# A change to a kernel

A Trainium2 kernel in Tile for eight cores. Each change is traced through the code before it is run; then its result is given, and at the end why.

## The inputs

From the reference program:

~~~python
D_MODEL = 1024
BATCH = 1
SEQ = 512
DEPTH = 2
CHUNK = 64
N_EVEN = (DEPTH + 1) // 2
N_ODD = DEPTH // 2
RMS_EPS = 1e-6
ROPE_THETA = 10000.0
DN_HEADS = 4
DN_DK = 128
DN_DV = 128
DN_CONV = 4
DN_QK = DN_HEADS * DN_DK
DN_V = DN_HEADS * DN_DV
DIFF_HEADS = 4
DIFF_HD = 64
DIFF_QK = DIFF_HEADS * 2 * DIFF_HD
DIFF_V = DIFF_HEADS * 2 * DIFF_HD
Q_BLOCK = 128
IN0_SPLITS = (3 * DN_QK if DN_QK == DN_V else 2 * DN_QK + DN_V, DN_HEADS, DN_HEADS, DN_V, DIFF_QK, DIFF_QK, DIFF_V)
IN0_WIDTH = sum(IN0_SPLITS)
MIX0_OUT = DN_V + DIFF_V
CA_HEADS = 16
CA_HD = D_MODEL // CA_HEADS
CA_LEFT_CHUNKS = 8
REL_CLIP = 256
D_FF = 2816
FFN_CONV = 3
kernel_name = "hybrid_deltanet_diffattn_chunkband_convffn"
_drawn_inputs = setup_float32
def setup_float32(seed: int = 0) -> dict:
    key = jax.random.key(0)
    ks = iter(jax.random.split(key, 40))
    def nrm(shape, scale):
        return jax.random.normal(next(ks), shape, jnp.float32) * scale
    def gain(shape):
        return 1.0 + nrm(shape, 0.02)
    dt = jnp.exp(jax.random.uniform(next(ks), (N_EVEN, DN_HEADS), jnp.float32, math.log(1e-3), math.log(1e-1)))
    return {
        "x": nrm((BATCH, SEQ, D_MODEL), 1.0),
        "even_norm_mix": gain((N_EVEN, D_MODEL)),
        "even_w_in": nrm((N_EVEN, D_MODEL, IN0_WIDTH), D_MODEL ** -0.5),
        "even_dn_conv": nrm((N_EVEN, DN_CONV, 2 * DN_QK + DN_V), DN_CONV ** -0.5),
        "even_dn_A_log": jnp.log(jax.random.uniform(next(ks), (N_EVEN, DN_HEADS), jnp.float32, 1.0, 16.0)),
        "even_dn_dt_bias": dt + jnp.log(-jnp.expm1(-dt)),
        "even_dn_norm": gain((N_EVEN, DN_DV)),
        "even_diff_lambda": nrm((N_EVEN, 4, DIFF_HD), 0.1),
        "even_diff_subln": gain((N_EVEN, 2 * DIFF_HD)),
        "even_w_out": nrm((N_EVEN, MIX0_OUT, D_MODEL), MIX0_OUT ** -0.5),
        "odd_norm_mix": gain((N_ODD, D_MODEL)),
        "odd_w_qkv": nrm((N_ODD, D_MODEL, 3 * CA_HEADS * CA_HD), D_MODEL ** -0.5),
        "odd_rel_bias": nrm((N_ODD, CA_HEADS, 2 * REL_CLIP + 1), 0.2),
        "odd_w_out": nrm((N_ODD, CA_HEADS * CA_HD, D_MODEL), (CA_HEADS * CA_HD) ** -0.5),
        "ffn_norm": gain((DEPTH, D_MODEL)),
        "ffn_w_in": nrm((DEPTH, D_MODEL, 2 * D_FF), D_MODEL ** -0.5),
        "ffn_conv_w": nrm((DEPTH, FFN_CONV, D_FF), FFN_CONV ** -0.5),
        "ffn_conv_b": nrm((DEPTH, D_FF), 0.01),
        "ffn_w_out": nrm((DEPTH, D_FF, D_MODEL), D_FF ** -0.5),
        "final_norm": gain((D_MODEL,)),
    }
def setup_float32(seed=0):
    import zlib
    import numpy as np
    out = dict(_drawn_inputs(seed))
    spreads = {}
    factors = {'even_dn_norm': 6.875,
     'even_diff_subln': 4.756,
     'odd_norm_mix': 8.0,
     'odd_rel_bias': 3.428,
     'ffn_norm': 3.089,
     'ffn_conv_b': 8.0,
     'final_norm': 2.828}
    for name, (base, spread) in spreads.items():
        noise = np.random.default_rng([zlib.crc32(name.encode()), seed]).standard_normal(out[name].shape)
        drawn = base * np.exp(spread * noise) if base else spread * noise
        out[name] = __import__('jax').numpy.asarray(drawn.astype(out[name].dtype))
    for name, factor in factors.items():
        out[name] = (out[name] * factor).astype(out[name].dtype)
    return out
def setup_inputs():
    return {k: jnp.asarray(v).astype(jnp.bfloat16) for k, v in setup_float32(0).items()}
~~~

## The kernel

This version passes the check below. Parts that the changes do not touch are left out, as marked.

~~~python
import contextlib
import math
import numpy as np
import ml_dtypes
import concourse.bass as bass
from concourse import mybir
ALLC = ("core_a", "core_b", "hbm")
F32 = mybir.dt.float32
BF = mybir.dt.bfloat16
HF = mybir.dt.float16
I32 = mybir.dt.int32
AF = mybir.ActivationFunctionType
ALU = mybir.AluOpType
AX = mybir.AxisListType
EPS = 1e-6
NEG = -1.0e30
GROUPS = [list(range(8))]
NP = 2
T = 512 // NP
TT = T // 128
KC = (128, 128, 96)
LAM_INIT = 0.8 - 0.6 * math.exp(-0.3 * 0)
def input_shard_spec():
    return {
        "even_w_out": (None, None, ALLC),
        "odd_w_out": (None, None, ALLC),
        "odd_rel_bias": (None, ALLC, None),
        "odd_norm_mix": (None, ALLC),
        "ffn_norm": (None, ALLC),
        "final_norm": (ALLC,),
        "ffn_conv_w": (None, None, ALLC),
        "ffn_conv_b": (None, ALLC),
        "ffn_w_out": (None, ALLC, None),
    }
CB = {}
def _consts():
    eye = np.eye(128, dtype=np.float32)
    parts = [("ident", eye), ("ones", np.ones((128, 128), np.float32))]
    j = np.arange(128)[:, None]
    i = np.arange(128)[None, :]
    same = (j // 64) == (i // 64)
    parts.append(("flip", eye[::-1].copy()))
    rot = np.zeros((128, 128), np.float32)
    for m in range(128):
        if (m % 64) < 32:
            rot[m + 32, m] = -1.0
        else:
            rot[m - 32, m] = 1.0
    parts.append(("rot", rot))
    parts.append(("strict", (same & (j < i)).astype(np.float32)))
    parts.append(("tri", (same & (j <= i)).astype(np.float32)))
    parts.append(("d4", ((j // 4 == i // 4) & (j < i)).astype(np.float32)))
    for b in (4, 8, 16, 32):
        parts.append((f"lv{b}", ((j // (2 * b) == i // (2 * b)) & (j % (2 * b) < b) & (i % (2 * b) >= b)).astype(np.float32)))
    parts.append(("amask", np.where((j < 64) & (i >= 64), NEG, 0.0).astype(np.float32)))
    o = 0
    for n, a in parts:
        CB[n] = (o, a.shape[1])
        o += a.shape[1]
    return np.concatenate([a for _, a in parts], axis=1).astype(ml_dtypes.bfloat16)
def _rope():
    inv = 1.0 / (10000.0 ** (np.arange(0, 64, 2, dtype=np.float32) / 64.0))
    ang = inv[np.arange(128) % 32][:, None] * np.arange(512, dtype=np.float32)[None, :]
    return np.concatenate([np.cos(ang), np.sin(ang)], axis=1).astype(np.float16)
def kernel(tc, ins, outs):
# ... lines 66 to 69 left out
    with (
        tc.sbuf_pool(name="sb", bufs=1) as sb,
        tc.sbuf_pool(name="wk", bufs=2) as wk,
        tc.psum_pool(name="pp", bufs=8) as pp,
        contextlib.ExitStack() as ctxs,
    ):
        _body(tc, nc, ins, out, cdram, cb_np.shape[1], sb, wk, pp, ctxs)
def _body(tc, nc, ins, out, cdram, CN, sb, wk, pp, ctxs):
    V, S, G, PE = nc.vector, nc.scalar, nc.gpsimd, nc.tensor
# ... lines 79 to 81 left out
    def ps(shape=(128, 512), dt=F32):
        return pp.tile(list(shape), dt, name="ps", tag="ps")
    cb = sb.tile([128, CN], BF, name="cb")
    S.dma_start(out=cb[:, 0:256], in_=cdram[:, 0:256])
    def C(n, a=0, b=None):
        o, w = CB[n]
        return cb[:, o + a : o + (w if b is None else b)]
    cs = z0.tile([128, 1024], HF, name="cs")
    csd = nc.inline_tensor(_rope(), name="kcs")
    x_sb = [z0.tile([128, 1024], BF, name=f"x{t}") for t in range(4)]
# ... lines 92 to 96 left out
    for j in range(3):
        w = z0.tile([128, 8, 128], BF, name=f"w0_{j}")
        nc.sync.dma_start(out=w[:], in_=wv0[:, :, bass.ds(woff + j * 512, 128)])
        W0.append(w)
    h4 = pid % 4
    wg = z0.tile([128, 8, 128], BF, name="w0_g")
    wab = z0.tile([128, 8, 64], BF, name="wab")
# ... lines 104 to 107 left out
    rows = z0.tile([64, 128], BF, name="rows")
    V.memset(rows[:], 0.0)
    S.dma_start(out=rows[0:8, :], in_=ins["even_norm_mix"][0].rearrange("(a p) -> a p", p=128))
    S.dma_start(out=rows[8:10, :], in_=ins["ffn_norm"][:, :])
    S.dma_start(out=rows[10:11, :], in_=ins["odd_norm_mix"][:, :])
    S.dma_start(out=rows[11:12, :], in_=ins["final_norm"][:].unsqueeze(0))
    S.dma_start(out=rows[12:13, :], in_=ins["even_dn_norm"][:, :])
    S.dma_start(out=rows[13:14, :], in_=ins["even_diff_subln"][:, :])
    for j in range(3):
        nc.sync.dma_start(out=rows[14 + 4 * j : 18 + 4 * j, :], in_=ins["even_dn_conv"][0][:, bass.ds(h4 * 128 + 512 * j, 128)])
    R_CW, R_CB = 26, 44
    for m, kc in enumerate(KC):
        S.dma_start(out=rows[R_CW + 6 * m : R_CW + 6 * m + 6, 0:kc], in_=ins["ffn_conv_w"].rearrange("l k c -> (l k) c")[:, m * 128 : m * 128 + kc])
        S.dma_start(out=rows[R_CB + 2 * m : R_CB + 2 * m + 2, 0:kc], in_=ins["ffn_conv_b"][:, m * 128 : m * 128 + kc])
    S.dma_start(out=cb[:, 256:CN], in_=cdram[:, 256:CN])
    S.dma_start(out=cs[:], in_=csd[:, :])
    alog = z0.tile([128, 2], BF, name="alog")
    nc.sync.dma_start(out=alog[:, 0:1], in_=ins["even_dn_A_log"][0:1, bass.ds(h4, 1)].to_broadcast([128, 1]))
    nc.sync.dma_start(out=alog[:, 1:2], in_=ins["even_dn_dt_bias"][0:1, bass.ds(h4, 1)].to_broadcast([128, 1]))
    lamt = z0.tile([128, 256], BF, name="lamt")
    S.dma_start(out=lamt[:], in_=ins["even_diff_lambda"].rearrange("a b c -> a (b c)").to_broadcast([128, 256]))
    xo = z0.tile([128, 4, 128], BF, name="xo")
    nc.sync.dma_start(out=xo[:], in_=ins["x"][0].rearrange("(t p) d -> p t d", p=128)[:, :, bass.ds(pid * 128, 128)])
    wo0 = sb.tile([128, 8, 128], BF, name="wo0")
    nc.sync.dma_start(out=wo0[:], in_=ins["even_w_out"][0].rearrange("(kt p) c -> p kt c", p=128))
    WF, WD = [], []
    def load_ffn(l):
        w = sb.tile([128, 8, 2, 352], BF, name=f"wf{l}")
        src = ins["ffn_w_in"][l].rearrange("(kt p) c -> p kt c", p=128)
        for a in range(2):
            nc.sync.dma_start(out=w[:, :, a, :], in_=src[:, :, bass.ds(pid * 352 + a * 2816, 352)])
        d = sb.tile([128, 3, 1024], BF, name=f"wd{l}")
        nc.sync.dma_start(out=d[:, 0:2, :], in_=ins["ffn_w_out"][l][0:256].rearrange("(m p) c -> p m c", p=128))
        nc.sync.dma_start(out=d[0:96, 2, :], in_=ins["ffn_w_out"][l][256:352])
        WF.append(w)
        WD.append(d)
    load_ffn(0)
    W1 = []
    wv1 = ins["odd_w_qkv"][0].rearrange("(kt p) c -> p kt c", p=128)
    for j in range(3):
        w = sb.tile([128, 8, 128], BF, name=f"w1_{j}")
        nc.sync.dma_start(out=w[:], in_=wv1[:, :, bass.ds(pid * 128 + j * 1024, 128)])
        W1.append(w)
    scr = nc.dram_tensor("rbext", [2, 769], BF)
    nc.sync.dma_start(out=scr[:, 256:769], in_=ins["odd_rel_bias"][0])
    for h in range(2):
        nc.sync.dma_start(out=scr[h, 0:256].unsqueeze(1), in_=ins["odd_rel_bias"][0][h : h + 1, 0:1].to_broadcast([256, 1]))
    U = sb.tile([128, 2, 512], BF, name="U")
    for h in range(2):
        src = bass.AP(scr, h * 769 + 1, [[1, 128], [1, 512]])
        nc.sync.dma_start(out=U[:, h, :], in_=src)
    wo1 = sb.tile([128, 8, 128], BF, name="wo1")
    nc.sync.dma_start(out=wo1[:], in_=ins["odd_w_out"][0].rearrange("(kt p) c -> p kt c", p=128))
    load_ffn(1)
    ident = C("ident")
    idf = sb.tile([128, 128], F32, name="idf")
    V.tensor_copy(idf[:], ident)
    idh = sb.tile([128, 128], HF, name="idh")
    V.tensor_copy(idh[:], ident)
    onesf = sb.tile([128, 128], F32, name="onesf")
    V.memset(onesf[:], 1.0)
    pr = ps((128, 64), BF)
# ... lines 170 to 175 stand in the diff
        a = wk.tile([128, n], F32, name=name + "a", tag="nwa")
        y = wk.tile([128, n], F32, name=name + "y", tag="nwy")
        t = wk.tile([128, n], F32, name=name + "t", tag="nwt")
        V.tensor_scalar(a[:], v, scale, eps, op0=ALU.mult, op1=ALU.add)
        V.tensor_scalar(t[:].bitcast(I32), a[:].bitcast(I32), 1, None, op0=ALU.logical_shift_right)
        V.tensor_scalar(y[:].bitcast(I32), t[:].bitcast(I32), -1, 0x5F3759DF, op0=ALU.mult, op1=ALU.add)
        r = sb.tile([128, n], F32, name=name)
        for it in range(2):
            o = r if it == 1 else y
            V.tensor_tensor(t[:], y[:], y[:], op=ALU.mult)
            V.scalar_tensor_tensor(t[:], t[:], -0.5, a[:], op0=ALU.mult, op1=ALU.mult)
            V.scalar_tensor_tensor(o[:], t[:], 1.5, y[:], op0=ALU.add, op1=ALU.mult)
        return r
    def bcast(colt, n, o, psum=None):
        p_ = ps()
        for t in range(n):
            PE.matmul(p_[:, t * 128 : (t + 1) * 128], lhsT=colt[:, t : t + 1].to_broadcast([128, 128]), rhs=idf[:], start=True, stop=True)
        S.activation(o, p_[:, 0 : n * 128], AF.Copy)
    ssq = z0.tile([128, 4], F32, name="ssq")
    junk = z0.tile([128, 1024], BF, name="junk")
    for t in range(4):
        S.activation(junk[:], x_sb[t][:], AF.Square, accum_out=ssq[:, t : t + 1])
    xT = [z0.tile([128, 512], HF, name=f"xT{k}") for k in range(8)]
    for k in range(8):
        p_ = ps((128, 512), BF)
        for t in range(4):
            PE.transpose(p_[:, t * 128 : (t + 1) * 128], x_sb[t][:, k * 128 : (k + 1) * 128], ident)
        if k % 2 == 0:
            S.activation(xT[k][:], p_[:], AF.Copy, scale=col[:, k : k + 1])
        else:
            V.tensor_scalar(xT[k][:], p_[:], col[:, k : k + 1], None, op0=ALU.mult)
    r0 = newton(ssq[:], 4, 1.0 / 1024, EPS, "r0")
    rb0 = z0.tile([128, 512], F32, name="rb0")
    bcast(r0, 4, rb0[:])
    xres = []
    p_ = ps((128, 512), BF)
    for t in range(4):
        PE.transpose(p_[:, t * 128 : (t + 1) * 128], xo[:, t, :], ident)
    for p in range(NP):
        xr = sb.tile([128, T], F32, name=f"xr0_{p}")
        V.tensor_copy(xr[:], p_[:, p * T : (p + 1) * T])
        xres.append(xr)
    P0 = []
    for j in range(2):
        p_ = ps()
        for k in range(8):
            PE.matmul(p_[:], lhsT=W0[j][:, k, :], rhs=xT[k][:], start=(k == 0), stop=(k == 7))
        pre = z0.tile([128, 516], HF, name=f"pre{j}")
        V.memset(pre[:, 0:4], 0.0)
        V.tensor_tensor(pre[:, 4:516], p_[:], rb0[:], op=ALU.mult)
        P0.append(pre)
    oT = [sb.tile([128, T], HF, name=f"oT{p}") for p in range(NP)]
    def silu2(o, z, n=512):
        th = wk.tile([128, 512], HF, name="th", tag="th")
        S.activation(th[:, 0:n], z, AF.Tanh, scale=0.5)
        V.scalar_tensor_tensor(o, th[:, 0:n], 1.0, z, op0=ALU.add, op1=ALU.mult)
# ... lines 232 to 238 stand in the diff
        pre = z0.tile([128, 516], HF, name="pre2")
        V.memset(pre[:, 0:4], 0.0)
        V.tensor_tensor(pre[:, 4:516], p_[:], rb0[:], op=ALU.mult)
        P0.append(pre)
        pab = ps()
        for k in range(8):
            PE.matmul(pab[0:64, :], lhsT=wab[:, k, :], rhs=xT[k][:], start=(k == 0), stop=(k == 7))
        ab = z0.tile([64, 512], F32, name="ab")
        V.tensor_tensor(ab[:], pab[0:64, :], rb0[0:64, :], op=ALU.mult)
        z = z0.tile([1, 512], F32, name="z")
        e1 = z0.tile([1, 512], F32, name="e1")
        af = z0.tile([128, 2], F32, name="af")
        V.tensor_copy(af[:], alog[:])
        V.tensor_scalar(z[:], ab[0:1, :], af[0:1, 1:2], None, op0=ALU.add)
        S.activation(e1[:], z[:], AF.Abs)
        S.activation(e1[:], e1[:], AF.Exp, scale=-1.0)
        ea = z0.tile([1, 1], F32, name="ea")
        S.activation(ea[:], af[0:1, 0:1], AF.Exp)
        S.activation(e1[:], e1[:], AF.Ln, bias=1.0)
        V.scalar_tensor_tensor(z[:], z[:], 0.0, e1[:], op0=ALU.max, op1=ALU.add)
        V.tensor_scalar(z[:], z[:], ea[:], -1.0, op0=ALU.mult, op1=ALU.mult)
        rs = z0.tile([1, 512], F32, name="rs")
        G.memset(rs[:], 1.0)
        G.memset(rs[:].rearrange("p (c i) -> p c i", i=64)[:, :, 0:1], 0.0)
        gc = z0.tile([1, 512], F32, name="gc")
        V.tensor_tensor_scan(gc[:], rs[:], z[:], 0.0, op0=ALU.mult, op1=ALU.add)
        beta = z0.tile([64, 512], F32, name="beta")
        S.activation(beta[32:33, :], ab[32:33, :], AF.Tanh, scale=0.5)
        V.tensor_scalar(beta[32:33, :], beta[32:33, :], 1.0, 0.5, op0=ALU.add, op1=ALU.mult)
        pg = ps()
        PE.matmul(pg[:], lhsT=onesf[0:1, :], rhs=gc[:], start=True, stop=True)
        GB = z0.tile([128, 512], F32, name="GB")
        V.tensor_copy(GB[:], pg[:])
        pb = ps()
        PE.matmul(pb[:], lhsT=onesf[32:33, :], rhs=beta[32:33, :], start=True, stop=True)
        BB = z0.tile([128, 4, 128], HF, name="BB")
        V.tensor_tensor(BB[:], pb[:].rearrange("p (t i) -> p t i", t=4), C("strict").unsqueeze(1).to_broadcast([128, 4, 128]), op=ALU.mult)
        pc, pc2 = ps(), ps()
        for t in range(4):
            PE.matmul(pc[:, t : t + 1], lhsT=gc[:, t * 128 : (t + 1) * 128], rhs=onesf[0:1, 0:1], start=True, stop=True)
            PE.matmul(pc2[:, t : t + 1], lhsT=beta[32:33, t * 128 : (t + 1) * 128], rhs=onesf[32:33, 0:1], start=True, stop=True)
        gb = z0.tile([128, 8], F32, name="gb")
        V.tensor_copy(gb[:, 0:4], pc[:, 0:4])
        V.tensor_copy(gb[:, 4:8], pc2[:, 0:4])
        glc = z0.tile([128, 4], F32, name="glc")
        GBv = GB[:].rearrange("p (t c i) -> p t c i", t=4, c=2)
# ... lines 285 to 287 left out
        V.tensor_tensor(kdc[:], glc[:], gb[:, 0:4], op=ALU.subtract)
        S.activation(kdc[:], kdc[:], AF.Exp)
        bg = z0.tile([128, 4], F32, name="bg")
        S.activation(bg[:], gb[:, 0:4], AF.Exp)
        V.tensor_tensor(bg[:], bg[:], gb[:, 4:8], op=ALU.mult)
        hbt = sb.tile([128, 4], F32, name="hbt")
        V.tensor_scalar(hbt[:], gb[:, 4:8], 0.5, None, op0=ALU.mult)
        glb = z0.tile([128, 8], F32, name="glb")
        S.activation(glb[:], GB[:].rearrange("p (c i) -> p c i", i=64)[:, :, 63], AF.Exp)
        eg = z0.tile([128, 512], HF, name="eg")
        S.activation(eg[:], GB[:], AF.Exp)
        DT = z0.tile([128, 4, 128], F32, name="DT")
        for t in range(4):
            V.tensor_scalar(DT[:, t, :], GB[:, t * 128 : (t + 1) * 128], gb[:, t : t + 1], 0.0, op0=ALU.subtract, op1=ALU.min)
        S.activation(DT[:], DT[:], AF.Exp)
        y = []
        for j in range(3):
            pcv = ps()
            for a in range(4):
                PE.matmul(pcv[:], lhsT=dg[:, 4 * j + a, :], rhs=P0[j][:, 1 + a : 513 + a], start=(a == 0), stop=(a == 3))
            yj = z0.tile([128, 512], HF, name=f"y{j}")
            silu2(yj[:], pcv[:])
            y.append(yj)
        pn = ps()
        for j in range(2):
            sq = wk.tile([128, 512], BF, name="sq", tag="sq")
            S.activation(sq[:], y[j][:], AF.Square)
            for t in range(4):
                PE.matmul(pn[:, 4 * j + t : 4 * j + t + 1], lhsT=sq[:, t * 128 : (t + 1) * 128], rhs=C("ones", 0, 1), start=True, stop=True)
        rqk = newton(pn[:, 0:8], 8, 1.0, 4.0 * EPS, "rqk")
        V.tensor_scalar(rqk[:, 0:4], rqk[:, 0:4], 128.0**-0.5, None, op0=ALU.mult)
        qk = []
        for j in range(2):
            bct = wk.tile([128, 512], F32, name="bct", tag="bct")
# ... lines 322 to 324 left out
            qk.append(n_)
# ... lines 326 to 329 left out
        pv = ps((128, 512), HF)
        pk = ps((128, 512), HF)
        for t in range(4):
            PE.transpose(pv[:, t * 128 : (t + 1) * 128], y[2][:, t * 128 : (t + 1) * 128], idh[:])
            PE.transpose(pk[:, t * 128 : (t + 1) * 128], kT[:, t * 128 : (t + 1) * 128], idh[:])
        for t in range(4):
            sl = slice(t * 128, (t + 1) * 128)
            V.tensor_scalar(vb[:, t, :], pv[:, sl], hbt[:, t : t + 1], None, op0=ALU.mult)
            V.tensor_scalar(kbg[:, t, :], pk[:, sl], bg[:, t : t + 1], None, op0=ALU.mult)
            S.activation(kd[:, t, :], pk[:, sl], AF.Copy, scale=kdc[:, t : t + 1])
        pkk, pqk = ps(), ps()
        for t in range(4):
            sl = slice(t * 128, (t + 1) * 128)
# ... lines 343 to 345 left out
        bc4 = lambda a: a.unsqueeze(1).to_broadcast([128, 4, 128])
# ... lines 347 to 353 left out
        G.tensor_tensor(qkT[:], tmp2[:], bc4(C("tri")), op=ALU.mult)
        lev = []
        for b in (4, 8, 16, 32):
            m_ = z0.tile([128, 4, 128], HF, name=f"L{b}")
            G.tensor_tensor(m_[:], NT[:], bc4(C(f"lv{b}")), op=ALU.mult)
            lev.append(m_)
        DTr = z0.tile([128, 4, 128], HF, name="DTr")
        V.tensor_tensor(DTr[:], NT[:], bc4(C("d4")), op=ALU.mult)
        pD = ps((128, 512), HF)
        for t in range(4):
            PE.transpose(pD[:, t * 128 : (t + 1) * 128], DTr[:, t, :], idh[:])
        Dn = z0.tile([128, 4, 128], HF, name="Dn")
        S.activation(Dn[:], v4(pD[:]), AF.Copy)
        ImD = z0.tile([128, 4, 128], HF, name="ImD")
        ImDT = z0.tile([128, 4, 128], HF, name="ImDT")
        V.tensor_tensor(ImD[:], bc4(ident), v4(pD[:]), op=ALU.subtract)
        V.tensor_tensor(ImDT[:], bc4(ident), DTr[:], op=ALU.subtract)
# ... lines 371 to 374 left out
        S.activation(D2T[:], v4(pd2[:]), AF.Copy)
        px, pxt = ps(), ps()
        for t in range(4):
            sl = slice(t * 128, (t + 1) * 128)
            PE.matmul(px[:, sl], lhsT=D2T[:, t, :], rhs=ImD[:, t, :], start=True, stop=True)
            PE.matmul(pxt[:, sl], lhsT=ImD[:, t, :], rhs=D2T[:, t, :], start=True, stop=True)
        X = z0.tile([128, 4, 128], HF, name="X0")
        XT = z0.tile([128, 4, 128], HF, name="XT0")
        V.tensor_tensor(X[:], ImD[:], v4(px[:]), op=ALU.add)
        V.tensor_tensor(XT[:], ImDT[:], v4(pxt[:]), op=ALU.add)
        for n, L in enumerate(lev):
            pt = ps()
            for t in range(4):
                PE.matmul(pt[:, t * 128 : (t + 1) * 128], lhsT=L[:, t, :], rhs=X[:, t, :], start=True, stop=True)
            tn = z0.tile([128, 4, 128], HF, name=f"tn{n}")
            S.activation(tn[:], v4(pt[:]), AF.Copy)
# ... lines 391 to 394 left out
            for t in range(4):
                sl = slice(t * 128, (t + 1) * 128)
# ... lines 397 to 399 left out
            if not last:
                Xn = z0.tile([128, 4, 128], HF, name=f"X{n+1}")
                V.tensor_tensor(Xn[:], X[:], v4(px[:]), op=ALU.subtract)
                X = Xn
# ... lines 404 to 407 left out
        for t in range(4):
            sl = slice(t * 128, (t + 1) * 128)
# ... lines 410 to 414 left out
        S.activation(u[:], v4(pu[:]), AF.Copy)
        An = z0.tile([128, 8, 128], HF, name="An")
        for half in range(2):
            pA = ps()
            for c4 in range(4):
                t, o = c4, half * 64
                PE.matmul(pA[:, c4 * 128 : (c4 + 1) * 128], lhsT=w[o : o + 64, t, :], rhs=kd[o : o + 64, t, :], start=True, stop=True)
            S.activation(An[:].rearrange("p (t c) m -> p c t m", c=2)[:, half], v4(pA[:]), AF.Copy, scale=-1.0)
# ... lines 423 to 430 left out
        for t in range(4):
            po = ps((128, 128))
            for cc in range(2):
                c, o = 2 * t + cc, cc * 64
                PE.matmul(po[:, o : o + 64], lhsT=u[:, t, :], rhs=qkT[:, t, o : o + 64], start=True, stop=(Sp is None))
                if Sp is not None:
                    PE.matmul(po[:, o : o + 64], lhsT=Sp[:], rhs=Qp[:, c * 64 : c * 64 + 64], start=False, stop=True)
                if c < 7:
                    pS = ps((128, 128))
                    PE.matmul(pS[:], lhsT=kd[o : o + 64, t, :], rhs=u[o : o + 64, t, :], start=True, stop=(Sp is None))
                    if Sp is not None:
                        PE.matmul(pS[:], lhsT=An[:, c, :], rhs=Sp[:], start=False, stop=True)
                    Sn = z0.tile([128, 128], HF, name=f"S{c}")
                    if Sp is None:
                        V.tensor_copy(Sn[:], pS[:])
                    else:
                        V.scalar_tensor_tensor(Sn[:], Sp[:], glb[:, c : c + 1], pS[:], op0=ALU.mult, op1=ALU.add)
                    Sp = Sn
            ot = ofull[:, t * 128 : (t + 1) * 128]
            S.activation(ot, po[:], AF.Copy)
# ... lines 451 to 458 left out
        G.tensor_scalar(gw[:], col[:, 12:13], 0.5, None, op0=ALU.mult)
        for p in range(NP):
            finish(p, gw, gs)
    ofull = z0.tile([128, 512], F32, name="ofull")
    def finish(p, gcol, gate):
        sq = wk.tile([128, 512], BF, name="sq", tag="sq")
        of = ofull[:, p * T : (p + 1) * T]
        S.activation(sq[:, 0:T], of, AF.Square)
        pn = ps()
        for t in range(TT):
            PE.matmul(pn[:, t : t + 1], lhsT=sq[:, t * 128 : (t + 1) * 128], rhs=C("ones", 0, 1), start=True, stop=True)
        ro = newton(pn[:, 0:TT], TT, 1.0 / 128, EPS, f"ro{p}_{0 if gate is None else 1}")
        bct = wk.tile([128, 512], F32, name="bct", tag="bct")
        bcast(ro, TT, bct[:, 0:T])
        if gate is None:
            V.scalar_tensor_tensor(oT[p][:], of, gcol, bct[:, 0:T], op0=ALU.mult, op1=ALU.mult)
        else:
            t_ = wk.tile([128, 512], F32, name="fin", tag="fin")
            V.scalar_tensor_tensor(t_[:, 0:T], of, gcol[:], bct[:, 0:T], op0=ALU.mult, op1=ALU.mult)
            V.tensor_tensor(oT[p][:], t_[:, 0:T], gate[:, p * T : (p + 1) * T], op=ALU.mult)
    def diff():
        vt = z0.tile([128, 4, 128], HF, name="vt")
        p_ = ps()
# ... lines 482 to 487 left out
        for j in range(2):
            pr_ = ps()
            PE.matmul(pr_[:], lhsT=C("rot"), rhs=P0[j][:, 4:516], start=True, stop=True)
            a_ = wk.tile([128, 512], F32, name="ra", tag="ra")
            b_ = wk.tile([128, 512], F32, name="rb", tag="rb")
            V.scalar_tensor_tensor(a_[:], P0[j][:, 4:516], 0.125 if j == 0 else 1.0, cs[:, 0:512], op0=ALU.mult, op1=ALU.mult)
            V.scalar_tensor_tensor(b_[:], pr_[:], 0.125 if j == 0 else 1.0, cs[:, 512:1024], op0=ALU.mult, op1=ALU.mult)
            r_ = z0.tile([128, 512], HF, name=f"rope{j}")
            V.tensor_tensor(r_[:], a_[:], b_[:], op=ALU.add)
            rp.append(r_)
# ... lines 498 to 500 left out
        ls = z0.tile([128, 2], F32, name="ls")
        V.tensor_reduce(ls[:], lp[:], axis=AX.X, op=ALU.add)
        S.activation(ls[:], ls[:], AF.Exp)
        lam = z0.tile([128, 1], F32, name="lam")
        V.scalar_tensor_tensor(lam[:], ls[:, 0:1], LAM_INIT, ls[:, 1:2], op0=ALU.add, op1=ALU.subtract)
        sw = z0.tile([128, 1], F32, name="sw")
        V.tensor_scalar(sw[:], col[:, 13:14], 1.0 - LAM_INIT, None, op0=ALU.mult)
        for t in range(4):
            L = (t + 1) * 128
            Pm, rc = [], []
            for m in range(2):
                p_ = ps()
                PE.matmul(p_[:, 0:L], lhsT=rp[0][m * 64 : m * 64 + 64, t * 128 : L], rhs=rp[1][m * 64 : m * 64 + 64, 0:L], start=True, stop=False)
                PE.matmul(p_[:, L - 128 : L], lhsT=ident, rhs=C("amask"), start=False, stop=True)
                nm = wk.tile([128, 1], F32, name="nm", tag="nm")
                V.reduce_max(nm[:], p_[:, 0:L], axis=AX.X, negate=True)
                P_ = wk.tile([128, 512], HF, name="P", tag=f"P{m}")
                sm = wk.tile([128, 1], F32, name="sm", tag="sm")
                S.activation(P_[:, 0:L], p_[:, 0:L], AF.Exp, bias=nm[:], accum_out=sm[:])
                r_ = wk.tile([128, 1], F32, name="rc", tag=f"rc{m}")
                V.reciprocal(r_[:], sm[:])
                Pm.append(P_)
                rc.append(r_)
            V.tensor_scalar(rc[1][:], rc[1][:], lam[:], None, op0=ALU.mult)
            V.tensor_scalar(Pm[1][:, 0:L], Pm[1][:, 0:L], rc[1][:], None, op0=ALU.mult)
            A = wk.tile([128, 512], HF, name="A", tag="A")
            V.scalar_tensor_tensor(A[:, 0:L], Pm[0][:, 0:L], rc[0][:], Pm[1][:, 0:L], op0=ALU.mult, op1=ALU.subtract)
            attn_out(A, t, [(vt, 0, 128)], ofull[:, t * 128 : L])
        for p in range(NP):
            finish(p, sw[:], None)
    def attn_out(A, t, vals, dst):
        n = t + 1
        pt = ps((128, 512), HF)
        for b in range(n):
            PE.transpose(pt[:, b * 128 : (b + 1) * 128], A[:, b * 128 : (b + 1) * 128], idh[:])
        AT = wk.tile([128, 512], HF, name="AT", tag="AT")
        S.activation(AT[:, 0 : n * 128], pt[:, 0 : n * 128], AF.Copy)
        (vt_, lo, hi) = vals[0]
        po = ps((128, 128))
        for b in range(n):
            PE.matmul(po[:], lhsT=vt_[:, b, lo:hi], rhs=AT[:, b * 128 : (b + 1) * 128], start=(b == 0), stop=(b == n - 1))
        V.tensor_copy(dst, po[:])
    pidc = nc.partition_id()
    with tc.If(pidc < 4) as cmp:
        deltanet()
    with cmp.Else():
# ... lines 547 to 710 stand in the diff
~~~

## The check

Each version is built for the chip and then run in the instruction-level simulator with its race detector on. The run must end, and the outputs must be finite and agree with the reference within bounds. A version can fail by a data race, a semaphore race, a deadlock, NaN or inf, wrong values, a read of memory that it has not written, or a refusal by the build. The simulator fills memory that was never written with NaN and refuses most reads of bytes that still belong to an earlier tile. Tile gives a tile its slot at its first write; tiles of one tag take their slots in the order in which the code first writes them, while other ready work may be reordered; a deadlock over slots is found when the kernel is built.

## Change 1, to the kernel above

~~~diff
--- before.py
+++ after.py
@@ -170,6 +170,14 @@
     PE.transpose(pr[:], rows[:], ident[0:64, 0:64])
     col = sb.tile([128, 64], F32, name="col")
     V.tensor_copy(col[:], pr[:])
+    DG = []
+    for l in range(2):
+        d = sb.tile([128, 9, 128], BF, name=f"fdg{l}")
+        for m in range(3):
+            for a in range(3):
+                r_ = R_CW + 6 * m + 3 * l + a
+                V.tensor_scalar(d[:, 3 * m + a, :], ident, col[:, r_ : r_ + 1], None, op0=ALU.mult)
+        DG.append(d)
     hb = sb.tile([128, 6], F32, name="hb")
     G.tensor_scalar(hb[:], col[:, R_CB : R_CB + 6], 0.5, None, op0=ALU.mult)
     def newton(v, n, scale, eps, name, pool=None):
@@ -232,7 +240,7 @@
     def deltanet():
         dg = z0.tile([128, 12, 128], BF, name="dg")
         for a in range(12):
-            G.tensor_scalar(dg[:, a, :], ident, col[:, 14 + a : 15 + a], None, op0=ALU.mult)
+            V.tensor_scalar(dg[:, a, :], ident, col[:, 14 + a : 15 + a], None, op0=ALU.mult)
         p_ = ps()
         for k in range(8):
             PE.matmul(p_[:], lhsT=W0[2][:, k, :], rhs=xT[k][:], start=(k == 0), stop=(k == 7))
@@ -547,164 +555,296 @@
         diff()
     z0cm.__exit__(None, None, None)
     z1 = ctxs.enter_context(tc.sbuf_pool(name="z1", bufs=1, reuse_waits="tile"))
-    def gather(src, dst, tag):
-        with tc.collective(replica_groups=GROUPS, shared_outs=[d[:] for d in dst], sems=len(dst)) as cc:
-            inc = [cc.remote_dma_broadcast_einops(d[:], s_[:], remote_sem=cc.sems[i], repeat="R p f -> S p R f") for i, (d, s_) in enumerate(zip(dst, src))]
-            for i, d in enumerate(dst):
-                cc.wait_inc(cc.sems[i], inc[i], acquire=[d[:]])
-    def a2a(src, dst):
-        with tc.collective(replica_groups=GROUPS, shared_outs=[dst[:]], sems=1) as cc:
-            inc = cc.remote_dma_broadcast_einops(dst[:], src[:], remote_sem=cc.sems[0], rearrange="R p S f -> S p R f")
-            cc.wait_inc(cc.sems[0], inc, acquire=[dst[:]])
-    def outproj(src, wts, p, tag, gi):
-        ag = z1.tile([128, 8, T], HF, name=f"ago{tag}_{p}")
-        gather([src], [ag], tag)
+    ET = mybir.EngineType
+    W = T + 2 * TT
+    DST = {}
+    for nm_ in ("oa", "ob"):
+        for p in range(NP):
+            DST[nm_, p] = z1.tile([128, 8, T], HF, name=f"ag{nm_}_{p}")
+    for nm_ in ("xa", "xb", "xc", "xd"):
+        for p in range(NP):
+            DST[nm_, p] = z1.tile([128, 8, W], HF, name=f"ag{nm_}_{p}")
+    for nm_ in ("ra", "rb"):
+        for p in range(NP):
+            DST[nm_, p] = z1.tile([128, 8, T], HF, name=f"rc{nm_}_{p}")
+    keys = list(DST)
+    gu = [[z1.tile([128, 2, 516], HF, name=f"gu{l}_{m}") for m in range(3)] for l in range(2)]
+    for l in range(2):
+        for m in range(3):
+            V.memset(gu[l][m][:, 0, 0:4], 0.0)
+    ctxs.enter_context(tc.manual_schedule(engines={ET.PE, ET.DVE, ET.Activation}))
+    cc = ctxs.enter_context(tc.collective(replica_groups=GROUPS, shared_outs=[DST[k][:] for k in keys], sems=len(keys)))
+    SEM = {k: cc.sems[i] for i, k in enumerate(keys)}
+    def gather(key, src):
+        d = DST[key]
+        inc = cc.remote_dma_broadcast_einops(d[:], src[:], remote_sem=SEM[key], repeat="R p f -> S p R f")
+        cc.wait_inc(SEM[key], inc, acquire=[d[:]])
+    def a2a(key, src):
+        d = DST[key]
+        inc = cc.remote_dma_broadcast_einops(d[:], src[:], remote_sem=SEM[key], rearrange="R p S f -> S p R f")
+        cc.wait_inc(SEM[key], inc, acquire=[d[:]])
+    xres_ = xres
+    def addx(p, lhs, key_in, key_out, gi, half):
+        src = DST[key_in, p]
         p_ = ps()
         for k in range(8):
-            PE.matmul(p_[:, 0:T], lhsT=wts[:, k, :], rhs=ag[:, k, :], start=(k == 0), stop=(k == 7))
-        xn = z1.tile([128, T], F32, name=f"xr{tag}_{p}")
-        V.tensor_tensor(xn[:], p_[:, 0:T], xres[p][:], op=ALU.add)
-        xres[p] = xn
-        return send_x(p, tag, gi)
-    def send_x(p, tag, gi):
-        xn = xres[p]
-        xg = z1.tile([128, T], HF, name=f"xg{tag}_{p}")
-        V.tensor_scalar(xg[:], xn[:], col[:, gi : gi + 1], None, op0=ALU.mult)
+            PE.matmul(p_[:, 0:T], lhsT=lhs(k), rhs=src[:, k, :], start=(k == 0), stop=(k == 7))
+        xn = z1.tile([128, T], F32, name=f"xr{key_out}_{p}")
+        V.scalar_tensor_tensor(xn[:], p_[:, 0:T], half, xres_[p][:], op0=ALU.mult, op1=ALU.add)
+        xres_[p] = xn
         sq = wk.tile([128, 512], BF, name="sq", tag="sq")
         S.activation(sq[:, 0:T], xn[:], AF.Square)
-        pn = ps()
+        xg = z1.tile([128, W], HF, name=f"xg{key_out}_{p}")
+        V.tensor_scalar(xg[:, 0:T], xn[:], col[:, gi : gi + 1], None, op0=ALU.mult)
+        yield
         for t in range(TT):
-            PE.matmul(pn[:, t : t + 1], lhsT=sq[:, t * 128 : (t + 1) * 128], rhs=C("ones", 0, 1), start=True, stop=True)
-        st = z1.tile([128, TT], F32, name=f"st{tag}_{p}")
-        V.tensor_copy(st[:], pn[:, 0:TT])
-        xa = z1.tile([128, 8, T], HF, name=f"xa{tag}_{p}")
-        sa = z1.tile([128, 8, TT], F32, name=f"sa{tag}_{p}")
-        gather([xg, st], [xa, sa], tag)
+            PE.matmul(p_[:, T + t : T + t + 1], lhsT=sq[:, t * 128 : (t + 1) * 128], rhs=C("ones", 0, 1), start=True, stop=True)
+        V.tensor_copy(xg[:, T:W].bitcast(F32), p_[:, T : T + TT])
+        gather((key_out, p), xg)
+        yield
+    def rms_r(key, p):
+        xa = DST[key, p]
         ms = wk.tile([128, TT], F32, name="ms", tag="ms")
-        V.tensor_reduce(ms[:], sa[:].rearrange("p r t -> p t r"), axis=AX.X, op=ALU.add)
-        r = newton(ms[:], TT, 1.0 / 1024, EPS, f"r{tag}_{p}", z1)
-        return xa, r
-    def rb_of(r, tag, p):
-        rb = z1.tile([128, T], F32, name=f"rb{tag}_{p}")
+        V.tensor_reduce(ms[:], xa[:].bitcast(F32)[:, :, T // 2 : T // 2 + TT].rearrange("p r t -> p t r"), axis=AX.X, op=ALU.add)
+        return newton(ms[:], TT, 1.0 / 1024, EPS, f"r{key}_{p}")
+    def rb_of(r, key, p):
+        rb = z1.tile([128, T], F32, name=f"rbc{key}_{p}")
         bcast(r, TT, rb[:])
         return rb
-    DG = []
-    for l in range(2):
-        d = z1.tile([128, 9, 128], BF, name=f"fdg{l}")
-        for m in range(3):
+    def ffn(l, p, key, out_key):
+        xa = DST[key, p]
+        r = rms_r(key, p)
+        pg = [ps() for _ in range(2)]
+        gb_ = lambda m: gu[l][m]
+        c0 = 4 + p * T
+        rb = None
+        act = []
+        def proj(m, a, dst):
+            kc = KC[m]
+            for k in range(8):
+                PE.matmul(dst, lhsT=WF[l][:, k, a, m * 128 : m * 128 + kc], rhs=xa[:, k, 0:T], start=(k == 0), stop=(k == 7))
+        def evac(m, a, src):
+            kc = KC[m]
+            V.tensor_tensor(gu[l][m][0:kc, a, c0 : c0 + T], src, rb[0:kc, :], op=ALU.mult)
+        def conv(m, dst):
+            kc = KC[m]
             for a in range(3):
-                r_ = R_CW + 6 * m + 3 * l + a
-                G.tensor_scalar(d[:, 3 * m + a, :], ident, col[:, r_ : r_ + 1], None, op0=ALU.mult)
-        DG.append(d)
-    G.tensor_scalar(W1[0][:], W1[0][:], 0.125, None, op0=ALU.mult)
-    ctx = [[None] * 3 for _ in range(2)]
-    for l in range(2):
-        for m in range(3):
-            ctx[l][m] = z1.tile([128, 4], HF, name=f"cx{l}_{m}")
-            G.memset(ctx[l][m][:], 0.0)
-    def ffn(l, p, xa, r, tag, gi):
-        rb = rb_of(r, "f" + tag, p)
-        act = []
-        for m, kc in enumerate(KC):
-            p_ = ps()
-            for a in range(2):
-                for k in range(8):
-                    PE.matmul(p_[0:kc, a * T : (a + 1) * T], lhsT=WF[l][:, k, a, m * 128 : m * 128 + kc], rhs=xa[:, k, :], start=(k == 0), stop=(k == 7))
-            gu = wk.tile([128, 2, T + 4], HF, name="gu", tag=f"gu{m}")
-            G.tensor_copy(gu[0:kc, 0, 0:4], ctx[l][m][0:kc, :])
-            V.tensor_tensor(gu[0:kc, :, 4 : T + 4], p_[0:kc, :].rearrange("p (a t) -> p a t", a=2), rb[0:kc, :].unsqueeze(1).to_broadcast([kc, 2, T]), op=ALU.mult)
-            if p + 1 < NP:
-                G.tensor_copy(ctx[l][m][0:kc, :], gu[0:kc, 0, T : T + 4])
-            pc = ps()
-            for a in range(3):
-                PE.matmul(pc[0:kc, 0:T], lhsT=DG[l][0:kc, 3 * m + a, 0:kc], rhs=gu[0:kc, 0, 2 + a : 2 + a + T], start=(a == 0), stop=(a == 2))
+                PE.matmul(dst, lhsT=DG[l][0:kc, 3 * m + a, 0:kc], rhs=gu[l][m][0:kc, 0, c0 - 2 + a : c0 - 2 + a + T], start=(a == 0), stop=(a == 2))
+        def fin(m, src):
+            kc = KC[m]
             th = wk.tile([128, 512], HF, name="th", tag="th")
-            S.activation(th[0:kc, 0:T], pc[0:kc, 0:T], AF.Tanh, scale=0.5, bias=hb[0:kc, 2 * m + l : 2 * m + l + 1])
+            S.activation(th[0:kc, 0:T], src, AF.Tanh, scale=0.5, bias=hb[0:kc, 2 * m + l : 2 * m + l + 1])
             s1 = wk.tile([128, T], HF, name="s1", tag="s1")
-            V.scalar_tensor_tensor(s1[0:kc, :], pc[0:kc, 0:T], col[0:kc, R_CB + 2 * m + l : R_CB + 2 * m + l + 1], gu[0:kc, 1, 4 : T + 4], op0=ALU.add, op1=ALU.mult)
+            V.scalar_tensor_tensor(s1[0:kc, :], src, col[0:kc, R_CB + 2 * m + l : R_CB + 2 * m + l + 1], gu[l][m][0:kc, 1, c0 : c0 + T], op0=ALU.add, op1=ALU.mult)
             a_ = wk.tile([128, T], HF, name="act", tag=f"act{m}")
             V.scalar_tensor_tensor(a_[0:kc, :], th[0:kc, 0:T], 1.0, s1[0:kc, :], op0=ALU.add, op1=ALU.mult)
             act.append(a_)
-        sg = z1.tile([128, 8, T], HF, name=f"sg{tag}_{p}")
-        for d2 in range(4):
-            p_ = ps()
+        H = lambda t, i, kc: t[0:kc, i * T : (i + 1) * T]
+        ga, gb = ps(), ps()
+        proj(0, 0, H(ga, 0, KC[0]))
+        yield
+        proj(1, 0, H(ga, 1, KC[1]))
+        rb = rb_of(r, key, p)
+        evac(0, 0, H(ga, 0, KC[0]))
+        evac(1, 0, H(ga, 1, KC[1]))
+        yield
+        proj(2, 0, H(gb, 0, KC[2]))
+        evac(2, 0, H(gb, 0, KC[2]))
+        yield
+        ua = ps()
+        proj(0, 1, H(gb, 1, KC[0]))
+        evac(0, 1, H(gb, 1, KC[0]))
+        yield
+        ca = ps()
+        conv(0, H(ca, 0, KC[0]))
+        fin(0, H(ca, 0, KC[0]))
+        proj(1, 1, H(ua, 0, KC[1]))
+        evac(1, 1, H(ua, 0, KC[1]))
+        yield
+        conv(1, H(ca, 1, KC[1]))
+        fin(1, H(ca, 1, KC[1]))
+        proj(2, 1, H(ua, 1, KC[2]))
+        evac(2, 1, H(ua, 1, KC[2]))
+        yield
+        cb_ = ps()
+        conv(2, H(cb_, 0, KC[2]))
+        fin(2, H(cb_, 0, KC[2]))
+        sg = z1.tile([128, 8, T], HF, name=f"sg{l}_{p}", tag=f"sg{p}")
+        po = [ps(), ps()]
+        def outp(p_, d2, ms_):
             for e in range(2):
                 d = 2 * d2 + e
-                for m, kc in enumerate(KC):
+                for m in ms_:
+                    kc = KC[m]
                     PE.matmul(p_[:, e * T : (e + 1) * T], lhsT=WD[l][0:kc, m, d * 128 : (d + 1) * 128], rhs=act[m][0:kc, :], start=(m == 0), stop=(m == 2))
+        def oev(p_, d2):
             o_ = sg[:, 2 * d2 : 2 * d2 + 2, :]
             i_ = p_[:].rearrange("p (a t) -> p a t", a=2)
             if d2 % 2 == 0:
                 S.activation(o_, i_, AF.Copy)
             else:
                 V.tensor_copy(o_, i_)
-        rc = z1.tile([128, 8, T], HF, name=f"rc{tag}_{p}")
-        a2a(sg, rc)
-        p_ = ps()
-        for k in range(8):
-            PE.matmul(p_[:, 0:T], lhsT=ident, rhs=rc[:, k, :], start=(k == 0), stop=(k == 7))
-        xn = z1.tile([128, T], F32, name=f"xr{tag}_{p}")
-        V.scalar_tensor_tensor(xn[:], p_[:, 0:T], 0.5, xres[p][:], op0=ALU.mult, op1=ALU.add)
-        xres[p] = xn
-        return send_x(p, "n" + tag, gi)
-    g0 = [outproj(oT[p], wo0, p, "a", 8) for p in range(NP)]
-    g1 = [ffn(0, p, *g0[p], "b", 10) for p in range(NP)]
+        for e in range(2):
+            outp(po[e], e, (0, 1))
+        yield
+        for e in range(2):
+            outp(po[e], e, (2,))
+            oev(po[e], e)
+        yield
+        for d2 in (2, 3):
+            p_ = ps()
+            outp(p_, d2, (0, 1, 2))
+            oev(p_, d2)
+            if d2 == 2:
+                yield
+        a2a((out_key, p), sg)
+        yield
     qk1 = z1.tile([128, 2, 512], HF, name="qk1")
     v1 = z1.tile([128, 4, 128], HF, name="v1")
-    o1 = [z1.tile([128, T], HF, name=f"o1_{p}") for p in range(NP)]
-    g2 = []
-    for p in range(NP):
-        xa, r = g1[p]
-        rb = rb_of(r, "q", p)
+    def qkv(p):
+        xa = DST["xb", p]
+        r = rms_r("xb", p)
         p_ = ps()
         for j in range(2):
             for k in range(8):
-                PE.matmul(p_[:, j * T : (j + 1) * T], lhsT=W1[j][:, k, :], rhs=xa[:, k, :], start=(k == 0), stop=(k == 7))
-        V.tensor_tensor(qk1[:, :, p * T : (p + 1) * T], p_[:].rearrange("p (a t) -> p a t", a=2), rb[:].unsqueeze(1).to_broadcast([128, 2, T]), op=ALU.mult)
+                PE.matmul(p_[:, j * T : (j + 1) * T], lhsT=W1[j][:, k, :], rhs=xa[:, k, 0:T], start=(k == 0), stop=(k == 7))
+            if j == 0:
+                yield
+        rb = rb_of(r, "xb", p)
+        for j in range(2):
+            V.scalar_tensor_tensor(qk1[:, j, p * T : (p + 1) * T], p_[:, j * T : (j + 1) * T], 0.125 if j == 0 else 1.0, rb[:], op0=ALU.mult, op1=ALU.mult)
+        yield
         pv = ps()
         for t in range(TT):
             for k in range(8):
                 PE.matmul(pv[:, t * 128 : (t + 1) * 128], lhsT=xa[:, k, t * 128 : (t + 1) * 128], rhs=W1[2][:, k, :], start=(k == 0), stop=(k == 7))
-            V.tensor_scalar(v1[:, p * TT + t, :], pv[:, t * 128 : (t + 1) * 128], r[:, t : t + 1], None, op0=ALU.mult)
-        for tl in range(TT):
-            t = p * TT + tl
-            n = t + 1
-            L = n * 128
-            po = ps((128, 128))
-            for h in range(2):
-                hs = slice(h * 64, h * 64 + 64)
-                p_ = ps()
-                PE.matmul(p_[:, 0:L], lhsT=qk1[hs, 0, t * 128 : L], rhs=qk1[hs, 1, 0:L], start=True, stop=False)
-                PE.matmul(p_[:, 0:L], lhsT=C("flip"), rhs=U[:, h, 512 - L : 512], start=False, stop=False)
-                PE.matmul(p_[:, L - 128 : L], lhsT=ident, rhs=C("amask"), start=False, stop=True)
-                nm = wk.tile([128, 1], F32, name="nm", tag="nm")
-                V.reduce_max(nm[:], p_[:, 0:L], axis=AX.X, negate=True)
-                P_ = wk.tile([128, 512], HF, name="P", tag=f"P{h}")
-                sm = wk.tile([128, 1], F32, name="sm", tag="sm")
-                S.activation(P_[:, 0:L], p_[:, 0:L], AF.Exp, bias=nm[:], accum_out=sm[:])
-                r_ = wk.tile([128, 1], F32, name="rc", tag=f"rc{h}")
-                V.reciprocal(r_[:], sm[:])
-                V.tensor_scalar(P_[:, 0:L], P_[:, 0:L], r_[:], None, op0=ALU.mult)
-                pt = ps((128, 512), HF)
-                for b in range(n):
-                    PE.transpose(pt[:, b * 128 : (b + 1) * 128], P_[:, b * 128 : (b + 1) * 128], idh[:])
-                AT = wk.tile([128, 512], HF, name="AT", tag="AT")
-                S.activation(AT[:, 0:L], pt[:, 0:L], AF.Copy)
-                for b in range(n):
-                    PE.matmul(po[hs, :], lhsT=v1[:, b, hs], rhs=AT[:, b * 128 : (b + 1) * 128], start=(b == 0), stop=(b == n - 1))
-            V.tensor_copy(o1[p][:, tl * 128 : (tl + 1) * 128], po[:])
-        g2.append(outproj(o1[p], wo1, p, "c", 9))
-    g3 = [ffn(1, p, *g2[p], "d", 11) for p in range(NP)]
-    for p in range(NP):
-        xa, r = g3[p]
+        for t in range(TT):
+            S.activation(v1[:, p * TT + t, :], pv[:, t * 128 : (t + 1) * 128], AF.Copy, scale=r[:, t : t + 1])
+        yield
+    def attn(p):
+        units = [(p * TT + tl, h) for tl in range(TT) for h in range(2)]
+        n_u = len(units)
+        o1 = z1.tile([128, T], HF, name=f"o1_{p}")
+        PS, PM, SM, PT, AT_, PO = {}, {}, {}, {}, {}, {}
+        def score(i):
+            t, h = units[i]
+            L = (t + 1) * 128
+            hs = slice(h * 64, h * 64 + 64)
+            p_ = ps()
+            PE.matmul(p_[:, 0:L], lhsT=C("flip"), rhs=U[:, h, 512 - L : 512], start=True, stop=False)
+            PE.matmul(p_[:, L - 128 : L], lhsT=ident, rhs=C("amask"), start=False, stop=False)
+            PE.matmul(p_[:, 0:L], lhsT=qk1[hs, 0, t * 128 : L], rhs=qk1[hs, 1, 0:L], start=False, stop=True)
+            nm = wk.tile([128, 1], F32, name="nm", tag="nm")
+            V.reduce_max(nm[:], p_[:, 0:L], axis=AX.X, negate=True)
+            P_ = wk.tile([128, 512], HF, name="P", tag=f"P{h}")
+            sm = wk.tile([128, 1], F32, name="sm", tag=f"sm{h}")
+            S.activation(P_[:, 0:L], p_[:, 0:L], AF.Exp, bias=nm[:], accum_out=sm[:])
+            PM[i], SM[i] = P_, sm
+        def scale(i):
+            t, h = units[i]
+            L = (t + 1) * 128
+            r_ = wk.tile([128, 1], F32, name="rc", tag=f"rc{h}")
+            V.reciprocal(r_[:], SM[i][:])
+            V.tensor_scalar(PM[i][:, 0:L], PM[i][:, 0:L], r_[:], None, op0=ALU.mult)
+        def trans(i):
+            t, h = units[i]
+            pt = ps((128, 512), HF)
+            for b in range(t + 1):
+                PE.transpose(pt[:, b * 128 : (b + 1) * 128], PM[i][:, b * 128 : (b + 1) * 128], idh[:])
+            A_ = wk.tile([128, 512], HF, name="AT", tag=f"AT{h}")
+            L = (t + 1) * 128
+            S.activation(A_[:, 0:L], pt[:, 0:L], AF.Copy)
+            AT_[i] = A_
+        def pv(i):
+            t, h = units[i]
+            hs = slice(h * 64, h * 64 + 64)
+            if h == 0:
+                PO[t] = ps((128, 128))
+            for b in range(t + 1):
+                PE.matmul(PO[t][hs, :], lhsT=v1[:, b, hs], rhs=AT_[i][:, b * 128 : (b + 1) * 128], start=(b == 0), stop=(b == t))
+            if h == 1:
+                tl = t - p * TT
+                V.tensor_copy(o1[:, tl * 128 : (tl + 1) * 128], PO[t][:])
+        for i in range(n_u + 3):
+            if i < n_u:
+                score(i)
+            if 0 <= i - 1 < n_u:
+                scale(i - 1)
+            if 0 <= i - 2 < n_u:
+                trans(i - 2)
+            if 0 <= i - 3 < n_u:
+                pv(i - 3)
+            if i == n_u + 2:
+                gather(("ob", p), o1)
+            yield
+    def final(p):
+        xa = DST["xd", p]
+        r = rms_r("xd", p)
         for t in range(TT):
             p_ = ps((128, 1024), HF)
             for k in range(8):
                 PE.transpose(p_[:, k * 128 : (k + 1) * 128], xa[:, k, t * 128 : (t + 1) * 128], idh[:])
             ob = wk.tile([128, 1024], BF, name="ob", tag="ob")
-            if t % 2 == 0:
-                V.tensor_scalar(ob[:], p_[:], r[:, t : t + 1], None, op0=ALU.mult)
-            else:
-                S.activation(ob[:], p_[:], AF.Copy, scale=r[:, t : t + 1])
+            V.tensor_scalar(ob[:, 0:512], p_[:, 0:512], r[:, t : t + 1], None, op0=ALU.mult)
+            S.activation(ob[:, 512:1024], p_[:, 512:1024], AF.Copy, scale=r[:, t : t + 1])
             tok = p * T + t * 128
             nc.sync.dma_start(out=out[0, tok : tok + 128, :], in_=ob[:])
+            yield
+    def run(g, n=99):
+        for _ in range(n):
+            if next(g, g) is g:
+                return
+    def weave(a, b, na=1, nb=1):
+        done = [False, False]
+        while not all(done):
+            for i, (g, n) in enumerate(((a, na), (b, nb))):
+                for _ in range(n):
+                    if next(g, g) is g:
+                        done[i] = True
+    wo = lambda w: lambda k: w[:, k, :]
+    eye = lambda k: idh[:]
+    for p in range(NP):
+        gather(("oa", p), oT[p])
+    run(addx(0, wo(wo0), "oa", "xa", 8, 1.0))
+    run(addx(1, wo(wo0), "oa", "xa", 8, 1.0))
+    run(ffn(0, 0, "xa", "ra"))
+    fB = ffn(0, 1, "xa", "ra")
+    rA = addx(0, eye, "ra", "xb", 10, 0.5)
+    run(fB, 5)
+    run(rA, 1)
+    run(fB, 1)
+    run(rA)
+    run(fB)
+    run(qkv(0))
+    rB = addx(1, eye, "ra", "xb", 10, 0.5)
+    aA = attn(0)
+    run(aA, 3)
+    run(rB, 1)
+    run(aA, 1)
+    run(rB)
+    run(aA)
+    run(qkv(1))
+    aB = attn(1)
+    oA = addx(0, wo(wo1), "ob", "xc", 9, 1.0)
+    run(aB, 2)
+    run(oA, 1)
+    run(aB, 1)
+    run(oA)
+    run(aB)
+    fA = ffn(1, 0, "xc", "rb")
+    oB = addx(1, wo(wo1), "ob", "xc", 9, 1.0)
+    run(fA, 4)
+    run(oB, 1)
+    run(fA, 1)
+    run(oB)
+    run(fA)
+    fB = ffn(1, 1, "xc", "rb")
+    rA = addx(0, eye, "rb", "xd", 11, 0.5)
+    run(fB, 5)
+    run(rA, 1)
+    run(fB, 1)
+    run(rA)
+    run(fB)
+    run(final(0))
+    run(addx(1, eye, "rb", "xd", 11, 0.5))
+    run(final(1))
~~~

### Trace

1. Hunks in order.
 - Hunk 1: `DG`, two `fdg{l}` tiles `[128, 9, 128]` BF, move from `z1` to `sb` and are written by VectorE from `ident` and `col`.
 - Hunk 2: the `dg` diagonals move from GpSimd to VectorE.
 - Hunk 3, setup: 16 `DST` tiles, one `tc.collective` with `sems=len(keys)`, persistent `gu[l][m]` `[128, 2, 516]`, `manual_schedule` for PE, DVE, Activation.
 - Hunk 3, `addx`/`rms_r`: the sums of squares ride in columns 256:260 of `xg`; the `ps` bank is shared by columns 0:256 and 256:258.
 - Hunk 3, `ffn`: becomes a generator with banks `ga`, `gb`, `ua`, `ca`, `cb_`, `po[0]`, `po[1]`; `outp` is split by `ms_`; `sg` gets tag `sg{p}`.
 - Hunk 3, `qkv`/`attn`/`final`: pipelined; the 0.125 moves to the evacuation; tags `sm{h}`, `AT{h}`.
 - Hunk 3, driver: `run(...)` interleaves the generators.

2. `DG` and `dg`. `V.tensor_scalar(d[:, 3 * m + a, :], ident, col[:, r_ : r_ + 1], ...)` has one SBUF tensor and a `[128, 1]` scalar. `col` is written one line above. The last index is r_ = 26+12+3+2 = 43, below `R_CB` = 44. Closed.

3. Does SBUF still fit in the `z1` phase?
 - `sb`, visible: cb 3072, wo0 2048, wf 22528, wd 12288, W1 6144, U 2048, wo1 2048, idf/idh/onesf 1280, col and hb about 288, xr0 2048, oT 1024, fdg 4608, small tiles about 480: 59904 bytes.
 - `z1`: oa/ob 16384, xa to xd 8×4160 = 33280, ra/rb 16384, gu 6×2064 = 12384, qk1/v1/o1 4096, xr 8192, xg 4160, rbc 6144, sg 8192: 109216.
 - `wk`, visible: about 41600 (th, s1, act, sq, bct, fin, ra, rb, P0, P1, A, three AT tags, ob).
 - Sum 210720, against about 208 KiB. The same sum for the old version is about 208900: the persistent `gu[l][m]` and `AT{h}` add, while the dropped `gu{m}` tags and the shared `sg{p}` subtract. It fits on the visible lines, though left-out lines may hold further tiles and the full `z0` sum cannot be formed.

4. The packed statistics. W = 256 + 4 = 260. `xg[:, T:W].bitcast(F32)` gives 2 words from byte 512. In `rms_r`, `xa[:].bitcast(F32)` is `[128, 8, 130]`, sliced 128:130. The widths agree and `DST[x*]` has the same W. The writer of columns 256:260 is `V.tensor_copy(xg[:, T:W].bitcast(F32), p_[:, T : T + TT])`, before `gather`. Closed.

5. The `addx` bank: the k loop finishes columns 0:256, and `xn` is read out before `sq` exists; then the statistics matmuls use `start=True` on column 256 and on 257. Their clear hits only finished groups, and no later non-start matmul lands there. Closed.

6. Conv history. For p=0, c0 = 4, and `c0 - 2 + a` reads from column 2; columns 0:4 are memset. For p=1, c0 = 260, and columns 258:260 were written by p=0's `evac` (4:260). The last read ends at 516, the tile width. The closure `rb` is assigned before the first `evac`. Closed.

7. Banks in `ffn`. `ga`: `proj(0, 0)` runs k=0..7 on columns 0:256 to its end, then `proj(1, 0)` starts columns 256:512. Its `start=True` clears bits over the bank, but group one is complete, and clearing bits keeps data. `gb` and `ua` do likewise, and `ca` finishes a=0..2 for each half. Closed.

8. Does the split `outp` keep one open group per bank? The lines are `for e in range(2):`, `for m in ms_:`, and a matmul to `p_[:, e * T : (e + 1) * T]` with `start=(m == 0), stop=(m == 2)`. The first call is `outp(po[e], e, (0, 1))`; for `po[0]` the PE order is:
 - e=0, m=0: start, columns 0:256, bits cleared then set for 0:256.
 - e=0, m=1: adds; columns 0:256 hold m0+m1. No stop: the group is still open.
 - e=1, m=0: `start=True` on columns 256:512 of the same `[128, 512]` F32 tile, exactly one 2 KiB bank.
 - e=1, m=1: adds on 256:512.

9. The Trainium skill's PSUM page states that a first matmul clears the written bits of the whole 2 KiB bank for every quadrant it writes, leaving data alone. `lhsT` has 128 columns, so all four quadrants are covered. After e=1, m=0, the bits for columns 0:256 are therefore clear while that group still waits for m=2.

10. After the yield, `outp(po[e], e, (2,))` issues for `po[0]`:
 - e=0, m=2: `start=False`; bits for 0:256 are clear, so it overwrites. Columns 0:256 become the m=2 product alone (K=96); m0 and m1 (K=256) are lost.
 - e=1, m=2: bits set, adds correctly.
 `po[1]` behaves the same. Then `oev` copies to `sg`: slots d=0 and d=2 hold only the 96-row part of the 352-row contraction; d=1 and d=3 are right. For d2=2 and 3, `outp(p_, d2, (0, 1, 2))` closes each e before the next and is right; the old code had the same closing order for all d2.

11. Could anything between the two calls set those bits again? The matmuls between them go to the other `po` tile, and two live tiles do not share a bank. Only TensorE writes change the bits. The finding stands in both layers and for both p, on every core.

12. Does it reach the output? `a2a` hands slot d to core d, so cores 0 and 2 sum eight short partials, and `scalar_tensor_tensor(... half, xres_[p][:])` puts them in the residual. Roughly three quarters of the FFN result is missing in 256 of 1024 channels, in layer 0 and again in layer 1. The old data is overwritten by finite products, so no NaN arises.

13. Remaining places.
 - `sg{p}` reuse: layer 1's `sg` must follow layer 0's remote DMA read; how Tile tracks that read in an open collective is not shown.
 - `attn`: `P{h}` of unit i-4 is transposed at iteration i-2, before `score(i)` writes the slot; two slots suffice. `PO[t]` halves lie in different quadrants, so h=1's start spares h=0. `score` starts with the full 0:L matmul. Closed.
 - `pg` in `ffn` is never written, so it takes no slot.
 - At most about six `ps` tiles are live at `run(rA, 1)`, against 8 slots. All cores send and wait in one order, so no slot or core cycle appears.
 - `qkv`: 0.125 is applied only for j == 0, replacing the removed `W1[0]` scaling. Closed.

14. Weighing: the bank-wide clear between e=0's m=1 and m=2 is certain on any schedule, since PE keeps the printed order, and the skill says the chip raises no error for it. The space margin and the `sg` reuse are only possible faults. The forecast is a run that ends with finite outputs away from the reference.

Verdict before the run: it gives wrong values (chance of passing: 4 in 100).

### Result

The version produced NaN or inf.

~~~text
concourse.bass_interp.WorkerFailure: Worker process crashed during simulation: 1 (exit code 1), 2 (exit code 1), 3 (exit code 1), 4 (exit code 1), 5 (exit code 1), 6 (exit code 1), 7 (exit code 1), 8 (exit code 1)
Worker 1 raised bass_rust.NonfiniteError: xgxa_0_1140 has 6 nan elements, 0.018028846153846156%
(The other workers' errors are in this exception's `raised`, and on stderr.)
~~~

## Trying a fix

The message names `xgxa_0_1140`, the `xg` tile of `addx(0, ...)` for `xa`: 128 x 260 is 33280 elements, and 6 of them are 0.018028846 percent. So the tile is judged as HF. The line `V.tensor_copy(xg[:, T:W].bitcast(F32), ...)` puts 256 F32 sums there, and the low half of a finite F32 word is an arbitrary bit pattern; one in 32 has all five fp16 exponent bits set, about 8 expected. The packing set it off when `gather` sends `xg` as HF. A repair must send values that are finite as HF. Storing each core's mean square over 128 channels as a real HF number does so, needs one column per token block, and keeps the single packed send; `rms_r` then scales by 1/8. The separate fault of trace steps 8 to 12 in `outp` was still hidden, and is mended by finishing each half before the next starts.

~~~diff
--- before.py
+++ after.py
@@ -557,5 +557,5 @@
     z1 = ctxs.enter_context(tc.sbuf_pool(name="z1", bufs=1, reuse_waits="tile"))
     ET = mybir.EngineType
-    W = T + 2 * TT
+    W = T + TT
     DST = {}
     for nm_ in ("oa", "ob"):
@@ -600,5 +600,5 @@
         for t in range(TT):
             PE.matmul(p_[:, T + t : T + t + 1], lhsT=sq[:, t * 128 : (t + 1) * 128], rhs=C("ones", 0, 1), start=True, stop=True)
-        V.tensor_copy(xg[:, T:W].bitcast(F32), p_[:, T : T + TT])
+        V.tensor_scalar(xg[:, T:W], p_[:, T : T + TT], 1.0 / 128, None, op0=ALU.mult)
         gather((key_out, p), xg)
         yield
@@ -606,6 +606,6 @@
         xa = DST[key, p]
         ms = wk.tile([128, TT], F32, name="ms", tag="ms")
-        V.tensor_reduce(ms[:], xa[:].bitcast(F32)[:, :, T // 2 : T // 2 + TT].rearrange("p r t -> p t r"), axis=AX.X, op=ALU.add)
-        return newton(ms[:], TT, 1.0 / 1024, EPS, f"r{key}_{p}")
+        V.tensor_reduce(ms[:], xa[:, :, T:W].rearrange("p r t -> p t r"), axis=AX.X, op=ALU.add)
+        return newton(ms[:], TT, 1.0 / 8, EPS, f"r{key}_{p}")
     def rb_of(r, key, p):
         rb = z1.tile([128, T], F32, name=f"rbc{key}_{p}")
@@ -672,6 +672,6 @@
         sg = z1.tile([128, 8, T], HF, name=f"sg{l}_{p}", tag=f"sg{p}")
         po = [ps(), ps()]
-        def outp(p_, d2, ms_):
-            for e in range(2):
+        def outp(p_, d2, ms_, es=(0, 1)):
+            for e in es:
                 d = 2 * d2 + e
                 for m in ms_:
@@ -686,8 +686,9 @@
                 V.tensor_copy(o_, i_)
         for e in range(2):
-            outp(po[e], e, (0, 1))
+            outp(po[e], e, (0, 1), (0,))
         yield
         for e in range(2):
-            outp(po[e], e, (2,))
+            outp(po[e], e, (2,), (0,))
+            outp(po[e], e, (0, 1, 2), (1,))
             oev(po[e], e)
         yield
~~~

Every column of `xg` now holds a true HF number, and all 258 are written. Rounding a mean square to HF costs at most about one part in 2048, which the square root halves, below the rounding of the HF data beside it. Each `po` half closes before the other half's `start=True`. Tiles shrink, and bank count is unchanged. Remaining risks are a refusal of 516-byte rows by the broadcast, and a hidden fault in the reuse of `sg{p}` or in the slots. Chance of passing: 77 in 100.

The patched version passed the check.

The pass confirms that sending the sums as true HF numbers ends the NaN report; the patched version was not run on a chip. The packed send stays. Against the NaN report the new format only makes the sent bytes acceptable to the finite check, since the old bytes were read back intact as fp32; the `outp` hunk is the part that removes a fault in the results. The try's sentence that a repair must send values finite as HF is too strict: a separate `F32` tile with its own send, as before the change, also keeps fp32 words out of an HF tile. It gives up fp32 statistics and, for each `po` tile, the early matmuls of the `e=1` half, which now wait for `m=2`. No run tested the `outp` hunk alone, so it is not proven that this hunk was needed for the pass.

## Why change 1 failed

The message shows that the bytes were judged by the dtype under which the tile is declared: its percentage fits 33280 elements of 16 bits. The finite check likely fired when `gather((key_out, p), xg)` read the tile as `HF`; the message names the tile, not the instruction. In the kernel before the change, `st` was its own `F32` tile with its own broadcast in `gather([xg, st], [xa, sa], tag)`.

On a chip only the checker objects: the send is a same-dtype copy, `rms_r` reads the sums back through `bitcast(F32)`, and the matmuls and transposes read only columns 0:256.

The trace in hindsight. Step 4 went wrong. It quoted `V.tensor_copy(xg[:, T:W].bitcast(F32), ...)`, compared widths and writer, and closed, without asking under what dtype the transfer reads the bytes: `gather` sends `src[:]` with no bitcast. Step 14's forecast of a run that ends with "finite outputs" is false for the same reason. Step 12's "no NaN arises" holds for the overwritten partial sums it speaks of, not for the run.

Steps 8 to 11 name a second fault that follows from the skill's PSUM rule. The tile named in the message is filled before any `ffn`, so the failing run had not reached it, and no run shows its effect. The patched version lacks it: the `e=0` half takes `m=2` before `outp(po[e], e, (0, 1, 2), (1,))` starts the other half.

To carry over. When a change packs fp32 values into a 16-bit float tile through a bitcast, look for every instruction or transfer that reads those bytes under the tile's own dtype: to a finite check, the low halves of fp32 numbers are NaN in about one pattern in 32 as fp16.
